# Layer-0 input normalisation: x and the gain columns laid out on the host, and the row scale spread across partitions by a ones-times-diagonal matmul

A Trainium2 kernel in raw Bass, reviewed for correctness before it was run.

## The reference

~~~python
import math
import jax, jax.numpy as jnp
from jax import lax
import numpy as np
D_MODEL = 1024
BATCH = 1
SEQ = 256
DEPTH = 2
N_MIXERS = 2
N_GLA_LAYERS = (DEPTH + 1) // 2
N_DIFF_LAYERS = DEPTH // 2
RMS_EPS = 1e-6
GLA_HEADS = 4
GLA_DK = D_MODEL // 2 // GLA_HEADS
GLA_DV = D_MODEL // GLA_HEADS
GLA_GATE_RANK = 16
GLA_TAU = 16.0
GLA_CHUNK = 64
GLA_QK = GLA_HEADS * GLA_DK
GLA_V = GLA_HEADS * GLA_DV
GLA_IN = 2 * GLA_QK + 2 * GLA_V + GLA_GATE_RANK
DIFF_HEADS = D_MODEL // 128
DIFF_DH = 64
DIFF_DV = 2 * DIFF_DH
DIFF_QK = 2 * DIFF_HEADS * DIFF_DH
DIFF_VW = DIFF_HEADS * DIFF_DV
DIFF_IN = 2 * DIFF_QK + DIFF_VW
ROPE_DIMS = DIFF_DH // 4
ROPE_THETA = 500000.0
Q_BLOCK = 128
PEER_HEADS = 8
PEER_NKEYS = 128
PEER_N_EXPERTS = PEER_NKEYS * PEER_NKEYS
PEER_DKEY = 128
PEER_TOPK = 16
PEER_TOKEN_BLOCK = 128
kernel_name = "hybrid_gla_diffattn_peer"
def rmsnorm(x, g):
    xf = x.astype(jnp.float32)
    y = xf * lax.rsqrt(jnp.mean(xf * xf, axis=-1, keepdims=True) + RMS_EPS)
    return (y * g.astype(jnp.float32)).astype(x.dtype)
def gla_mixer(h, w_in, w_gate_up, b_gate, g_norm, w_out):
    B, S, _ = h.shape
    nC = S // GLA_CHUNK
    proj = h @ w_in
    q, k, v, r, glr = jnp.split(
        proj, [GLA_QK, 2 * GLA_QK, 2 * GLA_QK + GLA_V, 2 * GLA_QK + 2 * GLA_V], axis=-1)
    glog = jax.nn.log_sigmoid((glr @ w_gate_up + b_gate).astype(jnp.float32)) / GLA_TAU
    def heads(t, d):
        return t.reshape(B, nC, GLA_CHUNK, GLA_HEADS, d).transpose(0, 3, 1, 2, 4)
    q = heads(q, GLA_DK) * (GLA_DK ** -0.5)
    k = heads(k, GLA_DK)
    v = heads(v, GLA_DV)
    cum = jnp.cumsum(heads(glog, GLA_DK), axis=3)
    last = cum[:, :, :, -1:, :]
    mid = cum[:, :, :, GLA_CHUNK // 2 - 1:GLA_CHUNK // 2, :]
    a = jnp.einsum('bhncd,bhnjd->bhncj', q * jnp.exp(cum - mid), k * jnp.exp(mid - cum))
    causal = jnp.tril(jnp.ones((GLA_CHUNK, GLA_CHUNK), dtype=bool))
    a = jnp.where(causal, a, 0.0)
    o_intra = jnp.einsum('bhncj,bhnjv->bhncv', a, v)
    kv = jnp.einsum('bhncd,bhncv->nbhdv', k * jnp.exp(last - cum), v)
    chunk_decay = jnp.exp(last[:, :, :, 0, :]).transpose(2, 0, 1, 3)
    def step(state, inp):
        dec, kv_c = inp
        return dec[..., None] * state + kv_c, state
    init = jnp.zeros((B, GLA_HEADS, GLA_DK, GLA_DV), kv.dtype)
    _, states = lax.scan(step, init, (chunk_decay, kv))
    o_inter = jnp.einsum('bhncd,nbhdv->bhncv', q * jnp.exp(cum), states)
    o = (o_intra + o_inter).transpose(0, 2, 3, 1, 4).reshape(B, S, GLA_HEADS, GLA_DV)
    o = rmsnorm(o, g_norm).reshape(B, S, GLA_V) * jax.nn.silu(r.astype(jnp.float32))
    return o.astype(h.dtype) @ w_out
def rope_partial(t, cos, sin):
    half = ROPE_DIMS // 2
    x1, x2, rest = t[..., :half], t[..., half:ROPE_DIMS], t[..., ROPE_DIMS:]
    return jnp.concatenate([x1 * cos - x2 * sin, x2 * cos + x1 * sin, rest], axis=-1).astype(t.dtype)
def diff_mixer(h, positions, w_in, lq1, lk1, lq2, lk2, g_norm, w_out, lambda_init):
    B, S, _ = h.shape
    nQ = S // Q_BLOCK
    proj = h @ w_in
    q, k, v = jnp.split(proj, [DIFF_QK, 2 * DIFF_QK], axis=-1)
    q = q.reshape(B, S, 2 * DIFF_HEADS, DIFF_DH)
    k = k.reshape(B, S, 2 * DIFF_HEADS, DIFF_DH)
    v = v.reshape(B, S, DIFF_HEADS, DIFF_DV)
    inv_freq = ROPE_THETA ** (-jnp.arange(0, ROPE_DIMS, 2, dtype=jnp.float32) / ROPE_DIMS)
    ang = positions.astype(jnp.float32)[..., None] * inv_freq
    cos, sin = jnp.cos(ang)[:, :, None, :], jnp.sin(ang)[:, :, None, :]
    q = rope_partial(q, cos, sin) * (DIFF_DH ** -0.5)
    k = rope_partial(k, cos, sin)
    q = q.reshape(B, S, DIFF_HEADS, 2, DIFF_DH)
    k = k.reshape(B, S, DIFF_HEADS, 2, DIFF_DH)
    lam = (jnp.exp(jnp.sum(lq1.astype(jnp.float32) * lk1.astype(jnp.float32)))
           - jnp.exp(jnp.sum(lq2.astype(jnp.float32) * lk2.astype(jnp.float32)))
           + lambda_init)
    qb = q.reshape(B, nQ, Q_BLOCK, DIFF_HEADS, 2, DIFF_DH).transpose(1, 0, 2, 3, 4, 5)
    key_idx = jnp.arange(S)
    def block(args):
        q_blk, i = args
        s = jnp.einsum('bqhmd,bkhmd->bhmqk', q_blk, k).astype(jnp.float32)
        q_idx = i * Q_BLOCK + jnp.arange(Q_BLOCK)
        mask = key_idx[None, :] <= q_idx[:, None]
        p = jax.nn.softmax(jnp.where(mask, s, -jnp.inf), axis=-1)
        attn = p[:, :, 0] - lam * p[:, :, 1]
        return jnp.einsum('bhqk,bkhv->bqhv', attn.astype(v.dtype), v)
    o = lax.map(block, (qb, jnp.arange(nQ)))
    o = o.transpose(1, 0, 2, 3, 4).reshape(B, S, DIFF_HEADS, DIFF_DV)
    o = rmsnorm(o, g_norm) * (1.0 - lambda_init)
    return o.reshape(B, S, DIFF_VW) @ w_out
def peer(h, w_query, sub_keys, expert_u, expert_v):
    B, S, D = h.shape
    tokens = h.reshape(-1, PEER_TOKEN_BLOCK, D)
    def block(x_blk):
        T = x_blk.shape[0]
        qry = (x_blk @ w_query).reshape(T, PEER_HEADS, 2, PEER_DKEY)
        scores = jnp.einsum('thpd,hpnd->thpn', qry, sub_keys).astype(jnp.float32)
        top_s, top_i = lax.top_k(scores, PEER_TOPK)
        cand_s = top_s[:, :, 0, :, None] + top_s[:, :, 1, None, :]
        cand_i = top_i[:, :, 0, :, None] * PEER_NKEYS + top_i[:, :, 1, None, :]
        cand_s = cand_s.reshape(T, PEER_HEADS, PEER_TOPK * PEER_TOPK)
        cand_i = cand_i.reshape(T, PEER_HEADS, PEER_TOPK * PEER_TOPK)
        best_s, best_pos = lax.top_k(cand_s, PEER_TOPK)
        idx = jnp.take_along_axis(cand_i, best_pos, axis=-1)
        gate = jax.nn.softmax(best_s, axis=-1)
        u = expert_u[idx]
        act = jax.nn.gelu(jnp.einsum('thkd,td->thk', u, x_blk), approximate=False)
        vsel = expert_v[idx]
        return jnp.einsum('thk,thkd->td', (gate * act).astype(vsel.dtype), vsel)
    return lax.map(block, tokens).reshape(B, S, D)
def setup_inputs(seed: int = 0) -> dict:
    key = jax.random.key(seed)
    ks = jax.random.split(key, 24)
    f32 = jnp.float32
    D = D_MODEL
    def nrm(k, shape, scale):
        return jax.random.normal(k, shape, f32) * scale
    x = jax.random.normal(ks[0], (BATCH, SEQ, D), f32)
    positions = jnp.broadcast_to(jnp.arange(SEQ, dtype=jnp.int32)[None, :], (BATCH, SEQ))
    return {
        "x": x,
        "positions": positions,
        "norm_mix": 1.0 + nrm(ks[1], (DEPTH, D), 0.02),
        "norm_ffn": 1.0 + nrm(ks[2], (DEPTH, D), 0.02),
        "norm_final": 1.0 + nrm(ks[3], (D,), 0.02),
        "gla_w_in": nrm(ks[4], (N_GLA_LAYERS, D, GLA_IN), D ** -0.5),
        "gla_w_gate_up": nrm(ks[5], (N_GLA_LAYERS, GLA_GATE_RANK, GLA_QK), GLA_GATE_RANK ** -0.5),
        "gla_b_gate": nrm(ks[6], (N_GLA_LAYERS, GLA_QK), 0.1),
        "gla_norm": 1.0 + nrm(ks[7], (N_GLA_LAYERS, GLA_HEADS, GLA_DV), 0.02),
        "gla_w_out": nrm(ks[8], (N_GLA_LAYERS, GLA_V, D), GLA_V ** -0.5),
        "diff_w_in": nrm(ks[9], (N_DIFF_LAYERS, D, DIFF_IN), D ** -0.5),
        "diff_lambda_q1": nrm(ks[10], (N_DIFF_LAYERS, DIFF_DH), 0.1),
        "diff_lambda_k1": nrm(ks[11], (N_DIFF_LAYERS, DIFF_DH), 0.1),
        "diff_lambda_q2": nrm(ks[12], (N_DIFF_LAYERS, DIFF_DH), 0.1),
        "diff_lambda_k2": nrm(ks[13], (N_DIFF_LAYERS, DIFF_DH), 0.1),
        "diff_norm": 1.0 + nrm(ks[14], (N_DIFF_LAYERS, DIFF_HEADS, DIFF_DV), 0.02),
        "diff_w_out": nrm(ks[15], (N_DIFF_LAYERS, DIFF_VW, D), DIFF_VW ** -0.5),
        "peer_w_query": nrm(ks[16], (DEPTH, D, PEER_HEADS * 2 * PEER_DKEY), D ** -0.5),
        "peer_sub_keys": nrm(ks[17], (DEPTH, PEER_HEADS, 2, PEER_NKEYS, PEER_DKEY), PEER_DKEY ** -0.5),
        "peer_u": nrm(ks[18], (DEPTH, PEER_N_EXPERTS, D), D ** -0.5),
        "peer_v": nrm(ks[19], (DEPTH, PEER_N_EXPERTS, D), PEER_HEADS ** -0.5),
    }
def reference(x, positions, norm_mix, norm_ffn, norm_final,
              gla_w_in, gla_w_gate_up, gla_b_gate, gla_norm, gla_w_out,
              diff_w_in, diff_lambda_q1, diff_lambda_k1, diff_lambda_q2, diff_lambda_k2,
              diff_norm, diff_w_out,
              peer_w_query, peer_sub_keys, peer_u, peer_v):
    h = x
    for i in range(DEPTH):
        hn = rmsnorm(h, norm_mix[i])
        j = i // N_MIXERS
        if i % N_MIXERS == 0:
            mix = gla_mixer(hn, gla_w_in[j], gla_w_gate_up[j], gla_b_gate[j],
                            gla_norm[j], gla_w_out[j])
        else:
            lambda_init = 0.8 - 0.6 * math.exp(-0.3 * i)
            mix = diff_mixer(hn, positions, diff_w_in[j], diff_lambda_q1[j], diff_lambda_k1[j],
                             diff_lambda_q2[j], diff_lambda_k2[j], diff_norm[j], diff_w_out[j],
                             lambda_init)
        h = h + mix.astype(h.dtype)
        ff = peer(rmsnorm(h, norm_ffn[i]), peer_w_query[i], peer_sub_keys[i], peer_u[i], peer_v[i])
        h = h + ff.astype(h.dtype)
    return rmsnorm(h, norm_final)
_drawn_inputs = setup_inputs
def setup_inputs(seed=0):
    import zlib
    import numpy as np
    out = dict(_drawn_inputs(seed))
    spreads = {}
    factors = {'norm_final': 3.006, 'diff_lambda_q1': 6.422, 'diff_norm': 3.406}
    for name, (base, spread) in spreads.items():
        noise = np.random.default_rng([zlib.crc32(name.encode()), seed]).standard_normal(out[name].shape)
        drawn = base * np.exp(spread * noise) if base else spread * noise
        out[name] = __import__('jax').numpy.asarray(drawn.astype(out[name].dtype))
    for name, factor in factors.items():
        out[name] = (out[name] * factor).astype(out[name].dtype)
    return out
~~~

## The kernel before

This version passed the check below.

Parts that the change does not touch are left out, as marked.

~~~python
import math
from contextlib import ExitStack
import numpy as np
import concourse.bass as bass
from concourse import mybir
P = 128
D = 1024
KD = D // P
SEQ = 256
NT = SEQ // P
EPS = 1e-6
NEG = -3.0e38
BANK = 512
GH, GDK, GDV, GCH, GRANK, GTAU = 4, 128, 256, 64, 16, 16.0
NCH = SEQ // GCH
DH, DDH, DDV = 8, 64, 128
ROPE, THETA = 16, 500000.0
PH, NK, TOPK = 8, 128, 16
HP = 2 * PH
SLOTS = PH * TOPK
PICKS = NT * SLOTS
NEXP = NK * NK
DIAGS = 8
LIST = 2 * TOPK
LISTS = SLOTS // LIST
TILES = 2 * NT
ROWS = TILES * SLOTS
FILL_NS = 1000
START = (0, 128, 256, 384)
BASE = (134, 262)
FINAL = 434
LANDED = 4
AHEAD = 7
TICKS = ROWS + LANDED + 4
IN_T, IN_STEP, TURN = 5, 0.65, 1.5
HEAD = 3
IN_END = [IN_T + KD * IN_STEP * (b + 1) + (TURN if b > 3 else 0) for b in range(6)]
ATT_T = IN_END[5] + TURN
NORM_O = ATT_T + (DH + 1) * HEAD + 1
OUT_T = NORM_O + 3
OUT_END = [OUT_T + 1 + KD * IN_STEP * (b + 1) for b in range(2)]
FFN_T = OUT_END[1] + 1
Q_T, Q_STEP = FFN_T + 4.5, 0.3
Q_END = [Q_T + 4 * KD * Q_STEP * (b + 1) for b in range(4)]
SEARCH_T, PAIR_T = Q_END[0] + 3, 16
SEARCH = [0, 6, 28, 50, 66, 84, 100, 112] + [t + SEARCH_T + PAIR_T * b for t in BASE for b in range(LISTS)]
SEARCH[10], SEARCH[11] = BASE[1] + 2, BASE[1] + IN_END[1] + 2
GATE_LAG, SETTLE_FIRST = 4, 8
ADD_T, HN2_T = (8, 10), 12
QUERY_T, QUERY_TICKS = {2: 10, 3: 22, 4: 38, 5: 56, 6: 74, 7: 90}, 14
TURN2_T = 16
UNITS = (("q", 0), ("q", 1), ("k", 0), ("k", 1), ("v", 0), ("v", 1), ("r", 0), ("r", 1), ("v", 2), ("out", 0),
# ... lines 53 to 67 left out
GROUPS = groups()
SUM_T = [first + size + LANDED + j for first, size in GROUPS for j in range(size)]
WBLK = KD * 512
A_Q, A_K, A_V, A_R, A_HX, A_KEYT = 24576, 25600, 26624, 28672, 28672, 30720
A_WQ = 8192
A_AT, A_ST, A_KN = (2560, 0), (3072, 512, 1536), 4096
A_QRY, A_SC = 2560, (3072, 3584, 0, 512)
A_HN, A_CAND, A_EQ = 26624, 28672, 29184
A_TS, A_TI, A_TIF, A_BS, A_BP, A_PAF, A_IJ, A_SM, A_GG = 24576, 24832, 25088, 25344, 25472, 25600, 25856, 26112, 26128
A_PA = A_TI
A_HALF = (0, 2048, 16384, 18432)
A_GAIN, A_DV, A_KT, A_KEYT1, A_FINAL = 22528, 26624, 28672, 30720, 30720
ROW = 2 * D
EARLY = ("spare", "raw0", "raw1", 6144, 4096, "work0", "work1", "work2", "work3")
LATE = (8192, 10240, 12288, 14336, 20480, "spare", "raw0", "raw1", 6144, 4096)
def homes():
    home, turn, before, last, used = [], [], [], {}, {}
    for n in range(ROWS):
        at = EARLY[n % len(EARLY)] if n < SLOTS else LATE[(n - SLOTS) % len(LATE)]
        home.append(at)
        turn.append(used.get(at, 0))
        before.append(last.get(at, -1))
        used[at], last[at] = used.get(at, 0) + 1, n
    return home, turn, before
HOME, TURNS, BEFORE = homes()
def trunk_kernel(nc, x, positions, norm_mix, norm_ffn, norm_final,
                 gla_in, gla_low, gla_w_gate_up, gla_b_gate, gla_norm, gla_out,
                 diff_in, lq1, lk1, lq2, lk2, diff_norm, diff_out,
                 peer_query, peer_keys_t, peer_uv, out):
    f32, f32r, bf16 = mybir.dt.float32, mybir.dt.float32r, mybir.dt.bfloat16
    i32, u32 = mybir.dt.int32, mybir.dt.uint32
    ALU, ACT, AX = mybir.AluOpType, mybir.ActivationFunctionType, mybir.AxisListType
    ctx = ExitStack()
    with ctx:
        def sb(name, shape, dt=f32):
            return ctx.enter_context(nc.sbuf_tensor(name, shape, dt))
        sems = {}
        def S(name):
            if name not in sems:
                sems[name] = ctx.enter_context(nc.semaphore(name))
            return sems[name]
        arena = sb("arena", [P, 32768])
        h = sb("h", [P, NT, D])
        hnT = sb("hnT", [P, NT, KD, P])
        raw = sb("raw", [P, 4, D])
        ident = sb("ident", [P, P])
        iota = sb("iota", [P, TOPK])
        causalT = sb("causalT", [P, P])
        causal_add = sb("causal_add", [P, P])
        hrows = sb("hrows", [P, NT, D])
        gains = sb("gains", [P, 36])
        gain_rows = sb("gain_rows", [36, P])
        stat = sb("stat", [P, 64])
        gate_up = hrows[0:GRANK, 1, 0:GH * GDK]
        gate_low = hrows[0:GRANK, 1, GH * GDK:GH * GDK + SEQ]
        pos_i = sb("pos_i", [P, NT], i32)
        w_glr = sb("w_glr", [P, KD, GRANK])
        g_e3 = sb("g_e3", [P, D])
        work = sb("work", [P, 8 * D])
        rt = sb("rt", [P, 576])
        spare = sb("spare", [P, ROW])
        bank_all = ctx.enter_context(nc.psum_tensor("banks", [P, 8 * BANK], f32))
        def bank(b, n=1):
            return bank_all[:, b * BANK:(b + n) * BANK]
        def ar(off, n):
            return arena[:, off:off + n]
        def unit_bank(kind, n):
            return 4 + (UNITS.index((kind, n)) + 1) % 4
        G_MIX, G_GLA, G_DIFF, G_BG, N_GAINS = 0, 16, 24, 32, 36
        ST_SS, ST_V, ST_Y, ST_T, ST_DEC = 0, 8, 16, 24, 32
        words = hnT[:].rearrange("p m k t -> p (m k t)")
        dots, acts, weights, places = (words[:, k * PICKS:(k + 1) * PICKS] for k in range(4))
        diags = g_e3
        def x1(unit, off=0, n=D):
            return work[:, unit * D + off:unit * D + off + n]
        X_HX, X_T, X_Q, X_K, X_QT, X_S, X_P, X_TMP = range(8)
        X_ATT, X_O, X_SQ, X_QRY, X_SC, X_CAND, X_EQ = X_HX, X_Q, X_K, X_Q, X_QT, X_P, X_HX
        def scores_of(b):
            return ar(A_SC[b], 512)
        def pair(n):
            at = HOME[n]
            if at in ("raw0", "raw1"):
                return raw[:].rearrange("p u d -> p (u d)")[:, int(at[3:]) * ROW:(int(at[3:]) + 1) * ROW]
            if at == "spare":
                return spare[:]
# ... lines 153 to 159 left out
        def wait_landed(engine, n):
            engine.wait_ge(S(f"pair_loaded_{HOME[n]}"), 16 * (TURNS[n] + 1))
        g_z, g_t, g_cum, g_x = (raw[:, u, :] for u in range(4))
        g_e1, g_e4, g_e2 = g_z, g_t, g_x
        g_ones = hrows[:, 0, :]
        block = ctx.enter_context(nc.Block())
        @block.sync
        def _(sp):
            for m in range(NT):
                sp.dma_start(h[:, m, :], x[0, m * P:(m + 1) * P, :]).then_inc(S(f"x{m}_loaded"), 16)
            sp.wait_ge(S("small_loaded"), 16 * 5)
            for half, loaded in ((0, "win_top_loaded"), (1, "win_bottom_loaded")):
                c0 = half * WBLK // 2
                sp.dma_start(ar(c0, WBLK // 2), gla_in[0][:, c0:c0 + WBLK // 2]).then_inc(S(loaded), 16)
            for j, lq in enumerate((lq1, lk1, lq2, lk2)):
                sp.dma_start(rt[:, 256 + 64 * j:256 + 64 * j + DDH], lq.broadcast_to([P, DDH])
                             ).then_inc(S("lam_loaded"), 16)
            sp.wait_ge(S("gate_done"), 1)
            sp.dma_start(hrows[:, 1, :], norm_ffn[0].rearrange("(a n) -> a n", a=1).broadcast_to([P, D])
                         ).then_inc(S("gffn_loaded"), 16)
            sp.dma_start(ar(A_KEYT, HP * P), peer_keys_t[0]).then_inc(S("keys_loaded"), 16)
            for blk in range(4):
                sp.wait_ge(S(("v_done", "r_done")[blk // 2]), NT + blk % 2 + 1)
                sp.dma_start(ar(A_WQ + blk * WBLK, WBLK), peer_query[0, blk]).then_inc(S(f"wq_loaded{blk}"), 16)
            sp.wait_ge(S("scores_done"), 4 * NT)
            sp.dma_start(ar(A_KEYT1, HP * P), peer_keys_t[1]).then_inc(S("keys1_loaded"), 16)
            sp.dma_start(ar(A_GAIN, D), norm_ffn[1].rearrange("(a n) -> a n", a=1).broadcast_to([P, D])
                         ).then_inc(S("gffn1_loaded"), 16)
            def load_halves(m, first, w, blocks):
                for j in range(2 * blocks):
                    n = 24 * m + first + j
                    if n == 0:
                        sp.wait_ge(S("listed"), NT * LISTS)
                    elif n > 3:
                        sp.wait_ge(S("half_used"), n - 3)
                    c0 = j % 2 * WBLK // 2
                    sp.dma_start(ar(A_HALF[n % 4], WBLK // 2), w[j // 2][:, c0:c0 + WBLK // 2]
                                 ).then_inc(S(f"half_loaded{n % 4}"), 16)
            for m in range(NT):
                load_halves(m, 0, diff_in, 6)
                load_halves(m, 12, diff_out, 2)
                load_halves(m, 16, peer_query[1], 4)
            sp.wait_ge(S("ffn1_rows"), NT)
            sp.dma_start(ar(A_GAIN, D), norm_final.rearrange("(a n) -> a n", a=1).broadcast_to([P, D])
                         ).then_inc(S("gfinal_loaded"), 16)
            for m in range(NT):
                sp.wait_ge(S("out_ready"), m + 1)
                sp.dma_start(out[0, m * P:(m + 1) * P, :], ar(A_FINAL + m * D, D)).then_inc(S("out_stored"), 16)
            sp.wait_ge(S("out_stored"), 16 * NT)
        @block.gpsimd
        def _(pool):
            pool.memset(ident[:], 0.0).then_inc(S("const0"), 1)
            pool.wait_ge(S("const0"), 1)
            pool.affine_select(out=ident[:], in_=ident[:], compare_op=ALU.not_equal, fill=1.0,
                               base=0, pattern=[[-1, P]], channel_multiplier=1
                               ).then_inc(S("ident_ready"), 1)
            pool.dma_start(w_glr[:].rearrange("p k n -> p (k n)"), gla_low).then_inc(S("glr_loaded"), 16)
            for m in range(NT):
                pool.wait_ge(S(f"x{m}_loaded"), 16)
            pool.wait_ge(S("small_loaded"), 16 * 5)
            for blk in range(1, 6):
                pool.dma_start(ar(blk * WBLK, WBLK), gla_in[blk]).then_inc(S(f"win_loaded{blk}"), 16)
            for blk in range(2):
                pool.dma_start(work[:, blk * WBLK:(blk + 1) * WBLK], gla_out[blk]).then_inc(S(f"wout_loaded{blk}"), 16)
            pool.memset(causalT[:], 1.0).then_inc(S("const0"), 1)
            pool.memset(causal_add[:], 0.0).then_inc(S("const0"), 1)
            pool.iota(iota[:], [[1, TOPK]], base=0, channel_multiplier=0,
                      allow_small_or_imprecise_dtypes=True).then_inc(S("const"), 1)
            pool.wait_ge(S("const0"), 3)
            pool.affine_select(out=causalT[:], in_=causalT[:], compare_op=ALU.is_ge, fill=0.0,
                               base=0, pattern=[[1, P]], channel_multiplier=-1
                               ).then_inc(S("const1"), 1)
            pool.affine_select(out=causal_add[:], in_=causal_add[:], compare_op=ALU.is_ge, fill=NEG,
                               base=0, pattern=[[-1, P]], channel_multiplier=1
                               ).then_inc(S("const"), 1)
            pool.wait_ge(S("const1"), 1)
            pool.memset(causalT[0:GCH, GCH:P], 0.0).then_inc(S("const"), 1)
            table = peer_uv.rearrange("l e d -> (l e) d")
            for n in range(ROWS):
                if n % LIST == 0:
                    pool.wait_ge(S("listed"), n // LIST + 1)
                if n == EARLY.index(4096):
                    pool.wait_ge(S("kv_done"), 3)
                if n == EARLY.index("work0"):
                    pool.wait_ge(S("out_done"), 3)
                if n == EARLY.index("work2"):
                    pool.wait_ge(S("out_done"), 4)
                if n == SLOTS:
                    pool.wait_ge(S("scores_done"), 4 * NT)
                if BEFORE[n] >= 0:
                    pool.wait_ge(S("v_used"), BEFORE[n] + 1)
                o = n % PICKS
                pool.indirect_dma_start(
                    pair(n), None, table,
                    bass.IndirectOffsetOnAxis(ap=places[:, o:o + 1].bitcast(u32), axis=0)
                    ).then_inc(S(f"pair_loaded_{HOME[n]}"), 16)
        @block.tensor
        def _(pe):
            pe.wait_ge(S("ident_ready"), 1)
            pe.wait_ge(S("small_loaded"), 16 * 5)
            nc.tensor.transpose(bank(7)[:, 0:N_GAINS], gain_rows[:], ident[0:N_GAINS, 0:N_GAINS]
                                ).then_inc(S("gains_transposed"), 1)
            def hx_transposes():
                for m, b in ((0, 0), (0, 1), (1, 0), (0, 2), (1, 1), (0, 3), (1, 2), (1, 3)):
                    if b == 0:
                        pe.wait_ge(S(f"hx{m}_ready"), 1)
                    for k in (2 * b, 2 * b + 1):
                        last = nc.tensor.transpose(
                            bank_all[:, k * SEQ + m * P:k * SEQ + (m + 1) * P],
                            ar(A_HX + m * D + k * P, P), ident[:])
                    if m:
                        last.then_inc(S("hx_transposed"), 1)
            def unit(kind, n):
                u = UNITS.index((kind, n))
                if u >= 4:
                    pe.wait_ge(S(f"{UNITS[u - 4][0]}_out"), UNITS[u - 4][1] + 1)
                return bank(unit_bank(kind, n))
            def gate_inner():
                pe.wait_ge(S("glr_loaded"), 16)
                for k in range(KD):
                    pe.wait_ge(S(("hnT_act", "hnT_dve")[k // 2 % 2]), k // 4 * 2 + k % 2 + 1)
                    last = nc.tensor.matmul(bank(4)[0:GRANK, 0:SEQ].rearrange("p (m t) -> p m t", m=NT), w_glr[:, k, :],
                                            hnT[:, :, k, :], start=(k == 0), stop=(k == KD - 1))
                last.then_inc(S("gate_inner_done"), 1)
            def gate():
                pe.wait_ge(S("gate_low_ready"), 1)
                for hh in range(GH):
                    last = nc.tensor.matmul(bank_all[:, hh * SEQ:(hh + 1) * SEQ],
                                            gate_up[:, hh * GDK:(hh + 1) * GDK], gate_low, start=True, stop=True)
                last.then_inc(S("gate_done"), 1)
            def turned_heads(kind, n, beside=None):
                blk = "qk".index(kind)
                if n == 0 and blk:
                    pe.wait_ge(S(f"win_loaded{blk}"), 16)
                dst = unit(kind, n)
                for j in range(2):
                    for k in range(KD):
                        if n == 0 and blk == 0 and j == 0 and k % 4 == 0:
                            pe.wait_ge(S("win_bottom_loaded" if k else "win_top_loaded"), 16)
                        w = ar(blk * WBLK + k * 512 + (2 * n + j) * P, P)
                        last = nc.tensor.matmul(dst[:, j * SEQ:(j + 1) * SEQ].rearrange("p (m t) -> p m t", m=NT), w,
                                                hnT[:, :, k, :], start=(k == 0), stop=(k == KD - 1))
                    if j == 0 and beside:
                        beside()
                last.then_inc(S(f"{kind}_done"), 1)
            def rows(kind, n, beside={}):
                m, half = n // 2, n % 2
                dst = unit(kind, n)
# ... lines 308 to 316 left out
                for k in range(KD):
                    if kind == "out":
                        pe.wait_ge(S(("oT_low", "oT_high")[k // 4]), 4 * m + k % 4 + 1)
                    last = nc.tensor.matmul(dst, hnT[:, m, k, :], w[:, k * 512:(k + 1) * 512],
                                            start=(k == 0), stop=(k == KD - 1))
                    if k == KD - 1:
# ... lines 323 to 338 left out
            def gla_kv(n):
# ... lines 340 to 352 left out
                last.then_inc(S("kv_done"), 1)
            def gla_out(m):
                pe.wait_ge(S("aT_ready"), m + 1)
                pe.wait_ge(S("states_ready"), 2 * m + 1)
# ... lines 357 to 382 left out
            def hn2_transposes(m):
                for k in range(KD):
# ... lines 385 to 388 left out
                    if k % 4 == 3:
                        last.then_inc(S("hn2_transposed"), 1)
            def query(m, b, beside=None):
                pe.wait_ge(S(f"wq_loaded{b}"), 16)
                pe.wait_ge(S("hn2T_ready"), 2 * m + 2)
# ... lines 394 to 434 left out
            def block1(t, dst):
                nonlocal halves
                for k in range(KD):
# ... lines 438 to 443 left out
                    if k % (KD // 2) == KD // 2 - 1:
                        last.then_inc(S("half_used"), 1)
                        halves += 1
            def turn(src, b, done):
                for k in range(KD):
                    last = nc.tensor.transpose(bank_all[:, b * BANK + k * P:b * BANK + (k + 1) * P],
# ... lines 450 to 532 left out
            def scores1(m, b):
                pe.wait_ge(S("keys1_loaded"), 16)
                pe.wait_ge(S("qry1_evicted"), 4 * m + b + 1)
                for g in range(4 * b, 4 * b + 4):
                    last = nc.tensor.matmul(bank(4 + b)[:, g % 4 * P:(g % 4 + 1) * P], x1(X_QRY, g * P, P),
                                            ar(A_KEYT1 + g * P, P), start=True, stop=True)
                last.then_inc(S("scores1_done"), 1)
            def query1(m, b, t):
# ... lines 541 to 543 left out
                for g in range(4):
                    for k in range(KD):
                        at(t + Q_STEP * (KD * g + k + 1))
                        w = A_HALF[(halves + k // (KD // 2)) % 4] + k % (KD // 2) * 512 + g * P
                        last = nc.tensor.matmul(bank(4 + b)[:, g * P:(g + 1) * P], ar(w, P), x1(X_T, k * P, P),
                                                start=(k == 0), stop=(k == KD - 1))
                    if g == 0 and b:
                        scores1(m, b - 1)
                last.then_inc(S("half_used"), 2)
                halves += 2
            def first_query():
                hn2_transposes(0)
                query(0, 0)
            hx_transposes()
            gate_inner()
            turned_heads("q", 0, gate)
            turned_heads("q", 1)
            turned_heads("k", 0)
            turned_heads("k", 1)
            rows("v", 0)
            gla_scores()
            rows("v", 1)
            rows("r", 0, {3: lambda: gla_kv(0), 5: lambda: gla_out(0)})
            rows("r", 1)
            rows("v", 2, {1: lambda: o_transposes(0)})
            rows("out", 0)
            rows("out", 1)
            rows("v", 3, {0: lambda: gla_kv(1), 3: first_query, 4: lambda: scores(0, 0)})
            rows("r", 2, {3: lambda: gla_kv(2)})
            rows("r", 3, {5: lambda: gla_out(1)})
            query(0, 1)
            o_transposes(1)
            scores(0, 1)
            rows("out", 2)
            rows("out", 3)
            at(QUERY_T[2])
            query(0, 2)
# ... lines 581 to 587 left out
            at(QUERY_T[7] + QUERY_TICKS + 2)
            scores(1, 3)
            for m in range(NT):
                layer1(m)
            at(TICKS)
        @block.scalar
        def _(act):
            A = nc.scalar.activation
            sl = S("small_loaded")
            for r0, src in ((0, norm_mix.rearrange("l (c p) -> (l c) p", p=P)),
                            (G_GLA, gla_norm[0].rearrange("h (c p) -> (h c) p", p=P)),
                            (G_DIFF, diff_norm[0]),
                            (G_BG, gla_b_gate.rearrange("l (c p) -> (l c) p", p=P))):
                act.dma_start(gain_rows[r0:r0 + src.shape[0], :], src).then_inc(sl, 16)
            act.dma_start(gate_up, gla_w_gate_up[0]).then_inc(sl, 16)
            act.dma_start(pos_i[:], positions.rearrange("o (m p) -> p (o m)", p=P),
                          allow_slow_non_contiguous=True).then_inc(S("pos_loaded"), 16)
            def root(n, width):
                act.wait_ge(S("mean_ready"), n)
                A(stat[:, ST_T:ST_T + width], stat[:, ST_V:ST_V + width], ACT.Sqrt).then_inc(S("root_ready"), 1)
            def hx_rows():
                act.preload_act_table(ACT.Sqrt)
                act.wait_ge(S("x0_loaded"), 16)
                A(ar(A_HX, D), h[:, 0, :], ACT.Square, accum_out=stat[:, ST_SS:ST_SS + 1]
                  ).then_inc(S("squares_summed"), 1)
                act.wait_ge(S("gains_transposed"), 1)
                A(gains[:], bank(7)[:, 0:N_GAINS], ACT.Copy).then_inc(S("gains_ready"), 1)
                root(1, NT)
                act.wait_ge(S("scale_ready"), 1)
                A(ar(A_HX + D, D), h[:, 1, :], ACT.Copy, scale=stat[:, ST_Y + 1:ST_Y + 2]).then_inc(S("hx1_ready"), 1)
            def hx_turned():
                act.wait_ge(S("gains_ready"), 1)
                for k in (0, 1, 4, 5):
                    act.wait_ge(S("hx_transposed"), k // 2 + 1)
                    A(hnT[:, :, k, :], bank_all[:, k * SEQ:(k + 1) * SEQ].rearrange("p (m t) -> p m t", m=NT), ACT.Copy,
                      scale=gains[:, G_MIX + k:G_MIX + k + 1]).then_inc(S("hnT_act"), 1)
            def gate_low_out():
                act.wait_ge(S("gate_inner_done"), 1)
                A(gate_low, bank(4)[0:GRANK, 0:SEQ], ACT.Copy).then_inc(S("gate_low_ready"), 1)
            def unit_out(kind, n, dst, function=ACT.Copy, scale=1.0):
                act.wait_ge(S(f"{kind}_done"), n + 1)
                A(dst, bank(unit_bank(kind, n)), function, scale=scale).then_inc(S(f"{kind}_out"), 1)
            def q_out(n):
                unit_out("q", n, ar(A_Q + n * 512, 512), scale=GDK ** -0.5)
            def k_out(n):
                unit_out("k", n, ar(A_K + n * 512, 512))
# ... lines 634 to 650 left out
            def gla_exp():
                act.wait_ge(S("act_chain"), 1)
                A(g_t, g_t, ACT.Exp, scale=-1.0).then_inc(S("act_chain"), 1)
            def gla_ln():
                act.wait_ge(S("act_chain"), 2)
                A(g_t, g_t, ACT.Ln, bias=1.0).then_inc(S("ln_ready"), 1)
            def gla_exps():
                act.wait_ge(S("x1_ready"), 1)
                A(g_e1, g_x, ACT.Exp, scale=1 / GTAU).then_inc(S("exps_ready"), 1)
                act.wait_ge(S("exps_ready"), 1)
                A(g_e2, g_x, ACT.Exp, scale=-1 / GTAU).then_inc(S("exps_ready"), 1)
                A(g_e3[:], g_cum, ACT.Exp, scale=1 / GTAU).then_inc(S("exps_ready"), 1)
                last_cum = g_cum.rearrange("p (g c) -> p g c", c=GCH)[:, :, GCH - 1]
                A(stat[:, ST_DEC:ST_DEC + GH * NCH], last_cum, ACT.Exp, scale=1 / GTAU).then_inc(S("exps_ready"), 1)
                act.wait_ge(S("x2_ready"), 1)
                A(g_e4, g_t, ACT.Exp, scale=1 / GTAU).then_inc(S("exps_ready"), 1)
            def gla_keys():
                act.wait_ge(S("kn_transposed"), 1)
                A(ar(A_KN, 1024), bank(2, 2), ACT.Copy).then_inc(S("kn_ready"), 1)
            def squared(m):
                return ar(A_HN + D, D) if m else raw[:, 0, :]
# ... lines 672 to 681 left out
            def o_turned(m, ks):
                for k in ks:
                    act.wait_ge(S("o_transposed"), 2 * m + k // 4 + 1)
                    A(hnT[:, m, k, :], bank_all[:, k * P:(k + 1) * P], ACT.Copy,
                      scale=gains[:, G_GLA + k:G_GLA + k + 1]).then_inc(S(("oT_low", "oT_high")[k // 4]), 1)
            def squares2(m):
                act.wait_ge(S("out_out"), 2 * m + 2)
# ... lines 689 to 691 left out
            def hn2_turned(m, half):
                act.wait_ge(S("hn2_transposed"), 2 * m + half + 1)
                A(ar(A_HN + m * D + half * 512, 512), bank(2 + half), ACT.Copy).then_inc(S("hn2T_ready"), 1)
            def sincos():
                act.wait_ge(S("angles_ready"), 1)
# ... lines 697 to 726 left out
            def at(t):
                nonlocal ticks, acted, raised
                while ticks < int(t):
# ... lines 730 to 735 left out
                    ticks += 1
            def evicted(dst, src, done, scale=1.0):
                A(dst, src, ACT.Copy, scale=scale).then_inc(S(done), 1)
            def gained1(turned, m, b, gain, done):
                act.wait_ge(S(turned), m + 1)
# ... lines 741 to 777 left out
            def layer1(m):
# ... lines 779 to 782 left out
                at(t + 3)
                gained1("mix_turned", m, 4, G_MIX + KD, "mix_T")
                for b in range(6):
                    at(t + IN_END[b])
# ... lines 787 to 792 left out
                act.wait_ge(S("k_turned"), m + 1)
                A(ar(A_KT, DH * SEQ).rearrange("p (h k) -> p h k", k=SEQ)[:, :, m * P:(m + 1) * P],
                  bank(6, 2).rearrange("p (h k) -> p h k", k=P), ACT.Copy).then_inc(S("k_T"), 1)
                diff(m, t + ATT_T)
                at(t + OUT_T)
                gained1("o1_turned", m, 6, G_DIFF, "o1_T")
                at(t + FFN_T)
                act.wait_ge(S("out1_added"), 2 * (m + 1))
# ... lines 801 to 807 left out
                    evicted(x1(X_QRY, b * 512, 512), bank(4 + b), "qry1_evicted")
                    at(t + Q_END[b] + 2)
                    act.wait_ge(S("scores1_done"), 4 * m + b + 1)
                    evicted(x1(X_SC, b * 512, 512), bank(4 + b), "sc1_evicted")
            def rows_copied():
                act.wait_ge(S("ffn1_rows"), NT)
                act.wait_ge(S("sc1_evicted"), 4 * NT)
                A(bank(6, 2), hrows[:, NT - 1, :], ACT.Copy).then_inc(S("rows_copied"), 1)
            hx_rows()
            hx_turned()
            gate_low_out()
            sincos()
            gla_abs()
            gla_exp()
            lam_exps()
            q_out(0)
            gla_ln()
            q_out(1)
            gla_exps()
# ... lines 827 to 879 left out
        def _(dve):
            V = nc.vector
            chain = 0
            def link(ins):
                nonlocal chain
                chain += 1
                ins.then_inc(S("dve_chain"), 1)
                dve.wait_ge(S("dve_chain"), chain)
            def rsqrt(ss, v, y, t, n, width, roots):
# ... lines 889 to 891 left out
                dve.wait_ge(S("root_ready"), roots)
                link(V.reciprocal(stat[:, y:y + n], stat[:, t:t + n]))
                link(V.scalar_tensor_tensor(out=stat[:, t:t + n], in0=stat[:, y:y + n], scalar=-0.5,
                                            in1=stat[:, y:y + n], op0=ALU.mult, op1=ALU.mult))
                link(V.tensor_tensor(stat[:, t:t + n], stat[:, t:t + n], stat[:, v:v + n], ALU.mult))
                V.scalar_tensor_tensor(out=stat[:, y:y + n], in0=stat[:, t:t + n], scalar=1.5,
                                       in1=stat[:, y:y + n], op0=ALU.add, op1=ALU.mult).then_inc(S("scale_ready"), 1)
                dve.wait_ge(S("scale_ready"), roots)
            def hx_rows():
                dve.wait_ge(S("x1_loaded"), 16)
                link(V.tensor_tensor_reduce(out=ar(A_HX + D, D), in0=h[:, 1, :], in1=h[:, 1, :], scale=1.0,
                                            scalar=0.0, op0=ALU.mult, op1=ALU.add,
                                            accum_out=stat[:, ST_SS + 1:ST_SS + 2]))
                dve.wait_ge(S("squares_summed"), 1)
                rsqrt(ST_SS, ST_V, ST_Y, ST_T, NT, D, 1)
                V.tensor_scalar(ar(A_HX, D), h[:, 0, :], stat[:, ST_Y:ST_Y + 1], None, ALU.mult
                                ).then_inc(S("hx0_ready"), 1)
            def hx_turned():
                dve.wait_ge(S("gains_ready"), 1)
                for k in (2, 3, 6, 7):
                    dve.wait_ge(S("hx_transposed"), k // 2 + 1)
                    V.tensor_scalar(hnT[:, :, k, :], bank_all[:, k * SEQ:(k + 1) * SEQ].rearrange("p (m t) -> p m t", m=NT),
                                    gains[:, G_MIX + k:G_MIX + k + 1], None, ALU.mult).then_inc(S("hnT_dve"), 1)
            def chunked(ap):
                return ap.rearrange("p (g c) -> p g c", c=GCH)
            def gla_z():
                dve.wait_ge(S("gate_done"), 1)
                for hh in range(GH):
                    last = V.tensor_scalar(g_z[:, hh * SEQ:(hh + 1) * SEQ], bank_all[:, hh * SEQ:(hh + 1) * SEQ],
                                           gains[:, G_BG + hh:G_BG + hh + 1], None, ALU.add)
                last.then_inc(S("z_ready"), 1)
            def gla_ones():
                link(V.memset(g_ones, 1.0))
                link(V.memset(chunked(g_ones)[:, :, 0], 0.0))
            def gla_scan():
                dve.wait_ge(S("z_ready"), 1)
                dve.wait_ge(S("ln_ready"), 1)
                link(V.scalar_tensor_tensor(out=g_z, in0=g_z, scalar=0.0, in1=g_t, op0=ALU.min, op1=ALU.subtract))
                link(V.tensor_tensor_scan(g_cum, g_ones, g_z, 0.0, ALU.mult, ALU.add))
            def gla_arguments():
                c = chunked(g_cum)
# ... lines 933 to 945 left out
            def gla_causal():
                for m in range(NT):
                    link(V.memset(ar(A_AT[m], GH * P), 0.0))
                dve.wait_ge(S("const"), 3)
                for m in range(NT):
                    dve.wait_ge(S("aT_done"), m + 1)
                    for hh in range(GH):
                        last = V.copy_predicated(ar(A_AT[m] + hh * P, P), causalT[:].bitcast(i32),
                                                 bank_all[:, (m * GH + hh) * P:(m * GH + hh + 1) * P])
                    last.then_inc(S("aT_ready"), 1)
            def gla_state(n):
# ... lines 957 to 979 left out
            def o_turned(m):
                for k in range(KD // 2, KD):
                    dve.wait_ge(S("o_transposed"), 2 * m + 2)
                    V.tensor_scalar(hnT[:, m, k, :], bank_all[:, k * P:(k + 1) * P], gains[:, G_GLA + k:G_GLA + k + 1],
                                    None, ALU.mult).then_inc(S("oT_high"), 1)
            def add_out(m, half):
                n = 2 * m + half
# ... lines 987 to 1034 left out
            def minus_lambda():
                dve.wait_ge(S("lam_exps"), 1)
                link(V.tensor_tensor(stat[:, 61:62], stat[:, 50:51], stat[:, 51:52], ALU.subtract))
                link(V.tensor_scalar(stat[:, 61:62], stat[:, 61:62], lam_init, -1.0, ALU.add, ALU.mult))
            def rope(src, m):
                v = x1(src).rearrange("p (g d) -> p g d", d=DDH)
                a, b = v[:, :, 0:8], v[:, :, 8:16]
# ... lines 1042 to 1159 left out
            def search(tile, b):
# ... lines 1161 to 1165 left out
                def used(ns):
                    nonlocal spent
                    spent += ns
                    at(min(t + spent / FILL_NS, latest))
                def two_rounds(n, ns, src, top, idx):
                    for r in range(2):
                        for kind in range(3 if r == 0 else 2):
# ... lines 1173 to 1296 left out
            search(2, 3)
            turned(1, 1)
            attended(1)
            for b in range(LISTS):
                search(3, b)
            at(FINAL)
            final(0)
            at(TICKS)
            final(1)
_INS = ["x", "positions", "norm_mix", "norm_ffn", "norm_final",
        "gla_in", "gla_low", "gla_w_gate_up", "gla_b_gate", "gla_norm", "gla_out",
        "diff_in", "diff_lambda_q1", "diff_lambda_k1", "diff_lambda_q2", "diff_lambda_k2",
        "diff_norm", "diff_out", "peer_query", "peer_keys_t", "peer_uv"]
_OUTS = [((1, SEQ, D), "float32")]
def kernel(**inputs):
    import numpy as _np
    import concourse.bacc as _bacc
    from concourse import mybir as _mybir
    from concourse.bass_utils import run_bass_kernel_spmd as _run
    nc = _bacc.Bacc("TRN2", target_bir_lowering=False, num_devices=1, dynamic_dma_scratch_size=4096)
    arrays, args = {}, []
    def blocks(w):
        return w.reshape(KD, P, -1, 512).transpose(2, 1, 0, 3).reshape(-1, P, WBLK)
    w_in = inputs["gla_w_in"][0]
    inputs["gla_in"] = blocks(w_in[:, 0:6 * 512])
    inputs["gla_low"] = w_in[:, 6 * 512:].reshape(KD, P, GRANK).transpose(1, 0, 2).reshape(P, KD * GRANK)
    inputs["gla_out"] = blocks(inputs["gla_w_out"][0])
    inputs["diff_in"] = blocks(inputs["diff_w_in"][0])
    inputs["diff_out"] = blocks(inputs["diff_w_out"][0])
    inputs["peer_query"] = _np.stack([blocks(w) for w in inputs["peer_w_query"]])
    inputs["peer_uv"] = _np.concatenate([inputs["peer_u"], inputs["peer_v"]], axis=2)
    inputs["peer_keys_t"] = _np.transpose(inputs["peer_sub_keys"], (0, 4, 1, 2, 3)).reshape(2, P, HP * NK)
    for name in _INS:
        a = _np.ascontiguousarray(inputs[name])
        arrays[f"in_{name}_dram"] = a
        args.append(nc.dram_tensor(f"in_{name}_dram", a.shape, _mybir.dt.from_np(a.dtype), kind="ExternalInput").ap())
    for i, (shape, dtype) in enumerate(_OUTS):
        dt = _mybir.dt.from_np(_np.dtype(dtype))
        args.append(nc.dram_tensor(f"out_{i}_dram", shape, dt, kind="ExternalOutput").ap())
    trunk_kernel(nc, *args)
    r = _run(nc, [arrays], core_ids=[0])
    return r.results[0]["out_0_dram"]
~~~

## The change

The start of the kernel no longer normalises x row-wise and turns it on the tensor engine. The host supplies x already turned (`x_t`), loaded straight into `hnT`, and the gains already as columns (`gains_t`). The two reciprocal-root scales are put on diagonals and multiplied by a matrix of ones, so that bank 7 holds each token's scale on every partition. The vector engine then applies gain and scale to `hnT` in place. This removes sixteen transposes, the gain transpose and their evictions from the head of the critical path.

~~~diff
--- before.py
+++ after.py
@@ -89,11 +89,11 @@
         before.append(last.get(at, -1))
         used[at], last[at] = used.get(at, 0) + 1, n
     return home, turn, before
 HOME, TURNS, BEFORE = homes()
-def trunk_kernel(nc, x, positions, norm_mix, norm_ffn, norm_final,
-                 gla_in, gla_low, gla_w_gate_up, gla_b_gate, gla_norm, gla_out,
-                 diff_in, lq1, lk1, lq2, lk2, diff_norm, diff_out,
+def trunk_kernel(nc, x, x_t, gains_t, positions, norm_ffn, norm_final,
+                 gla_in, gla_low, gla_w_gate_up, gla_out,
+                 diff_in, lq1, lk1, lq2, lk2, diff_out,
                  peer_query, peer_keys_t, peer_uv, out):
     f32, f32r, bf16 = mybir.dt.float32, mybir.dt.float32r, mybir.dt.bfloat16
     i32, u32 = mybir.dt.int32, mybir.dt.uint32
     ALU, ACT, AX = mybir.AluOpType, mybir.ActivationFunctionType, mybir.AxisListType
@@ -115,9 +115,8 @@
         causalT = sb("causalT", [P, P])
         causal_add = sb("causal_add", [P, P])
         hrows = sb("hrows", [P, NT, D])
         gains = sb("gains", [P, 36])
-        gain_rows = sb("gain_rows", [36, P])
         stat = sb("stat", [P, 64])
         gate_up = hrows[0:GRANK, 1, 0:GH * GDK]
         gate_low = hrows[0:GRANK, 1, GH * GDK:GH * GDK + SEQ]
         pos_i = sb("pos_i", [P, NT], i32)
@@ -132,9 +131,9 @@
         def ar(off, n):
             return arena[:, off:off + n]
         def unit_bank(kind, n):
             return 4 + (UNITS.index((kind, n)) + 1) % 4
-        G_MIX, G_GLA, G_DIFF, G_BG, N_GAINS = 0, 16, 24, 32, 36
+        G_MIX, G_GLA, G_DIFF, G_BG = 0, 16, 24, 32
         ST_SS, ST_V, ST_Y, ST_T, ST_DEC = 0, 8, 16, 24, 32
         words = hnT[:].rearrange("p m k t -> p (m k t)")
         dots, acts, weights, places = (words[:, k * PICKS:(k + 1) * PICKS] for k in range(4))
         diags = g_e3
@@ -166,9 +165,9 @@
         @block.sync
         def _(sp):
             for m in range(NT):
                 sp.dma_start(h[:, m, :], x[0, m * P:(m + 1) * P, :]).then_inc(S(f"x{m}_loaded"), 16)
-            sp.wait_ge(S("small_loaded"), 16 * 5)
+            sp.dma_start(hnT[:].rearrange("p m k t -> p (m k t)"), x_t).then_inc(S("xt_loaded"), 16)
             for half, loaded in ((0, "win_top_loaded"), (1, "win_bottom_loaded")):
                 c0 = half * WBLK // 2
                 sp.dma_start(ar(c0, WBLK // 2), gla_in[0][:, c0:c0 + WBLK // 2]).then_inc(S(loaded), 16)
             for j, lq in enumerate((lq1, lk1, lq2, lk2)):
@@ -213,11 +212,10 @@
             pool.affine_select(out=ident[:], in_=ident[:], compare_op=ALU.not_equal, fill=1.0,
                                base=0, pattern=[[-1, P]], channel_multiplier=1
                                ).then_inc(S("ident_ready"), 1)
             pool.dma_start(w_glr[:].rearrange("p k n -> p (k n)"), gla_low).then_inc(S("glr_loaded"), 16)
-            for m in range(NT):
-                pool.wait_ge(S(f"x{m}_loaded"), 16)
-            pool.wait_ge(S("small_loaded"), 16 * 5)
+            pool.wait_ge(S("xt_loaded"), 16)
+            pool.wait_ge(S("small_loaded"), 16 * 2)
             for blk in range(1, 6):
                 pool.dma_start(ar(blk * WBLK, WBLK), gla_in[blk]).then_inc(S(f"win_loaded{blk}"), 16)
             for blk in range(2):
                 pool.dma_start(work[:, blk * WBLK:(blk + 1) * WBLK], gla_out[blk]).then_inc(S(f"wout_loaded{blk}"), 16)
@@ -254,36 +252,29 @@
                     bass.IndirectOffsetOnAxis(ap=places[:, o:o + 1].bitcast(u32), axis=0)
                     ).then_inc(S(f"pair_loaded_{HOME[n]}"), 16)
         @block.tensor
         def _(pe):
-            pe.wait_ge(S("ident_ready"), 1)
-            pe.wait_ge(S("small_loaded"), 16 * 5)
-            nc.tensor.transpose(bank(7)[:, 0:N_GAINS], gain_rows[:], ident[0:N_GAINS, 0:N_GAINS]
-                                ).then_inc(S("gains_transposed"), 1)
-            def hx_transposes():
-                for m, b in ((0, 0), (0, 1), (1, 0), (0, 2), (1, 1), (0, 3), (1, 2), (1, 3)):
-                    if b == 0:
-                        pe.wait_ge(S(f"hx{m}_ready"), 1)
-                    for k in (2 * b, 2 * b + 1):
-                        last = nc.tensor.transpose(
-                            bank_all[:, k * SEQ + m * P:k * SEQ + (m + 1) * P],
-                            ar(A_HX + m * D + k * P, P), ident[:])
-                    if m:
-                        last.then_inc(S("hx_transposed"), 1)
+            def scale_rows():
+                pe.wait_ge(S("scale_diags"), NT)
+                for m in range(NT):
+                    last = nc.tensor.matmul(bank(7)[:, m * P:(m + 1) * P], ar(A_HX + NT * P, P), ar(A_HX + m * P, P),
+                                            start=True, stop=True)
+                last.then_inc(S("scale_spread"), 1)
             def unit(kind, n):
                 u = UNITS.index((kind, n))
                 if u >= 4:
                     pe.wait_ge(S(f"{UNITS[u - 4][0]}_out"), UNITS[u - 4][1] + 1)
                 return bank(unit_bank(kind, n))
             def gate_inner():
                 pe.wait_ge(S("glr_loaded"), 16)
                 for k in range(KD):
-                    pe.wait_ge(S(("hnT_act", "hnT_dve")[k // 2 % 2]), k // 4 * 2 + k % 2 + 1)
+                    pe.wait_ge(S("hnT_ready"), k + 1)
                     last = nc.tensor.matmul(bank(4)[0:GRANK, 0:SEQ].rearrange("p (m t) -> p m t", m=NT), w_glr[:, k, :],
                                             hnT[:, :, k, :], start=(k == 0), stop=(k == KD - 1))
                 last.then_inc(S("gate_inner_done"), 1)
             def gate():
                 pe.wait_ge(S("gate_low_ready"), 1)
+                pe.wait_ge(S("small_loaded"), 16 * 2)
                 for hh in range(GH):
                     last = nc.tensor.matmul(bank_all[:, hh * SEQ:(hh + 1) * SEQ],
                                             gate_up[:, hh * GDK:(hh + 1) * GDK], gate_low, start=True, stop=True)
                 last.then_inc(S("gate_done"), 1)
@@ -553,9 +544,9 @@
                 halves += 2
             def first_query():
                 hn2_transposes(0)
                 query(0, 0)
-            hx_transposes()
+            scale_rows()
             gate_inner()
             turned_heads("q", 0, gate)
             turned_heads("q", 1)
             turned_heads("k", 0)
@@ -593,13 +584,9 @@
         @block.scalar
         def _(act):
             A = nc.scalar.activation
             sl = S("small_loaded")
-            for r0, src in ((0, norm_mix.rearrange("l (c p) -> (l c) p", p=P)),
-                            (G_GLA, gla_norm[0].rearrange("h (c p) -> (h c) p", p=P)),
-                            (G_DIFF, diff_norm[0]),
-                            (G_BG, gla_b_gate.rearrange("l (c p) -> (l c) p", p=P))):
-                act.dma_start(gain_rows[r0:r0 + src.shape[0], :], src).then_inc(sl, 16)
+            act.dma_start(gains[:], gains_t).then_inc(sl, 16)
             act.dma_start(gate_up, gla_w_gate_up[0]).then_inc(sl, 16)
             act.dma_start(pos_i[:], positions.rearrange("o (m p) -> p (o m)", p=P),
                           allow_slow_non_contiguous=True).then_inc(S("pos_loaded"), 16)
             def root(n, width):
@@ -607,21 +594,12 @@
                 A(stat[:, ST_T:ST_T + width], stat[:, ST_V:ST_V + width], ACT.Sqrt).then_inc(S("root_ready"), 1)
             def hx_rows():
                 act.preload_act_table(ACT.Sqrt)
                 act.wait_ge(S("x0_loaded"), 16)
-                A(ar(A_HX, D), h[:, 0, :], ACT.Square, accum_out=stat[:, ST_SS:ST_SS + 1]
+                A(raw[:, 0, :], h[:, 0, :], ACT.Square, accum_out=stat[:, ST_SS:ST_SS + 1]
                   ).then_inc(S("squares_summed"), 1)
-                act.wait_ge(S("gains_transposed"), 1)
-                A(gains[:], bank(7)[:, 0:N_GAINS], ACT.Copy).then_inc(S("gains_ready"), 1)
                 root(1, NT)
-                act.wait_ge(S("scale_ready"), 1)
-                A(ar(A_HX + D, D), h[:, 1, :], ACT.Copy, scale=stat[:, ST_Y + 1:ST_Y + 2]).then_inc(S("hx1_ready"), 1)
-            def hx_turned():
-                act.wait_ge(S("gains_ready"), 1)
-                for k in (0, 1, 4, 5):
-                    act.wait_ge(S("hx_transposed"), k // 2 + 1)
-                    A(hnT[:, :, k, :], bank_all[:, k * SEQ:(k + 1) * SEQ].rearrange("p (m t) -> p m t", m=NT), ACT.Copy,
-                      scale=gains[:, G_MIX + k:G_MIX + k + 1]).then_inc(S("hnT_act"), 1)
+                act.wait_ge(sl, 16 * 2)
             def gate_low_out():
                 act.wait_ge(S("gate_inner_done"), 1)
                 A(gate_low, bank(4)[0:GRANK, 0:SEQ], ACT.Copy).then_inc(S("gate_low_ready"), 1)
             def unit_out(kind, n, dst, function=ACT.Copy, scale=1.0):
@@ -813,9 +791,8 @@
                 act.wait_ge(S("ffn1_rows"), NT)
                 act.wait_ge(S("sc1_evicted"), 4 * NT)
                 A(bank(6, 2), hrows[:, NT - 1, :], ACT.Copy).then_inc(S("rows_copied"), 1)
             hx_rows()
-            hx_turned()
             gate_low_out()
             sincos()
             gla_abs()
             gla_exp()
@@ -897,22 +874,27 @@
                 V.scalar_tensor_tensor(out=stat[:, y:y + n], in0=stat[:, t:t + n], scalar=1.5,
                                        in1=stat[:, y:y + n], op0=ALU.add, op1=ALU.mult).then_inc(S("scale_ready"), 1)
                 dve.wait_ge(S("scale_ready"), roots)
             def hx_rows():
+                link(V.memset(ar(A_HX + NT * P, P), 1.0))
                 dve.wait_ge(S("x1_loaded"), 16)
-                link(V.tensor_tensor_reduce(out=ar(A_HX + D, D), in0=h[:, 1, :], in1=h[:, 1, :], scale=1.0,
+                link(V.tensor_tensor_reduce(out=raw[:, 1, :], in0=h[:, 1, :], in1=h[:, 1, :], scale=1.0,
                                             scalar=0.0, op0=ALU.mult, op1=ALU.add,
                                             accum_out=stat[:, ST_SS + 1:ST_SS + 2]))
                 dve.wait_ge(S("squares_summed"), 1)
                 rsqrt(ST_SS, ST_V, ST_Y, ST_T, NT, D, 1)
-                V.tensor_scalar(ar(A_HX, D), h[:, 0, :], stat[:, ST_Y:ST_Y + 1], None, ALU.mult
-                                ).then_inc(S("hx0_ready"), 1)
+                dve.wait_ge(S("ident_ready"), 1)
+                for m in range(NT):
+                    V.tensor_scalar(ar(A_HX + m * P, P), ident[:], stat[:, ST_Y + m:ST_Y + m + 1], None, ALU.mult
+                                    ).then_inc(S("scale_diags"), 1)
             def hx_turned():
-                dve.wait_ge(S("gains_ready"), 1)
-                for k in (2, 3, 6, 7):
-                    dve.wait_ge(S("hx_transposed"), k // 2 + 1)
-                    V.tensor_scalar(hnT[:, :, k, :], bank_all[:, k * SEQ:(k + 1) * SEQ].rearrange("p (m t) -> p m t", m=NT),
-                                    gains[:, G_MIX + k:G_MIX + k + 1], None, ALU.mult).then_inc(S("hnT_dve"), 1)
+                dve.wait_ge(S("small_loaded"), 16 * 2)
+                dve.wait_ge(S("xt_loaded"), 16)
+                dve.wait_ge(S("scale_spread"), 1)
+                spread = bank(7)[:, 0:SEQ].rearrange("p (m t) -> p m t", m=NT)
+                for k in range(KD):
+                    V.scalar_tensor_tensor(out=hnT[:, :, k, :], in0=hnT[:, :, k, :], scalar=gains[:, G_MIX + k:G_MIX + k + 1],
+                                           in1=spread, op0=ALU.mult, op1=ALU.mult).then_inc(S("hnT_ready"), 1)
             def chunked(ap):
                 return ap.rearrange("p (g c) -> p g c", c=GCH)
             def gla_z():
                 dve.wait_ge(S("gate_done"), 1)
@@ -1302,12 +1284,12 @@
             at(FINAL)
             final(0)
             at(TICKS)
             final(1)
-_INS = ["x", "positions", "norm_mix", "norm_ffn", "norm_final",
-        "gla_in", "gla_low", "gla_w_gate_up", "gla_b_gate", "gla_norm", "gla_out",
+_INS = ["x", "x_t", "gains_t", "positions", "norm_ffn", "norm_final",
+        "gla_in", "gla_low", "gla_w_gate_up", "gla_out",
         "diff_in", "diff_lambda_q1", "diff_lambda_k1", "diff_lambda_q2", "diff_lambda_k2",
-        "diff_norm", "diff_out", "peer_query", "peer_keys_t", "peer_uv"]
+        "diff_out", "peer_query", "peer_keys_t", "peer_uv"]
 _OUTS = [((1, SEQ, D), "float32")]
 def kernel(**inputs):
     import numpy as _np
     import concourse.bacc as _bacc
@@ -1325,8 +1307,11 @@
     inputs["diff_out"] = blocks(inputs["diff_w_out"][0])
     inputs["peer_query"] = _np.stack([blocks(w) for w in inputs["peer_w_query"]])
     inputs["peer_uv"] = _np.concatenate([inputs["peer_u"], inputs["peer_v"]], axis=2)
     inputs["peer_keys_t"] = _np.transpose(inputs["peer_sub_keys"], (0, 4, 1, 2, 3)).reshape(2, P, HP * NK)
+    inputs["x_t"] = inputs["x"][0].reshape(NT, P, KD, P).transpose(3, 0, 2, 1).reshape(P, NT * KD * P)
+    rows = [inputs[n].reshape(-1, P) for n in ("norm_mix", "gla_norm", "diff_norm", "gla_b_gate")]
+    inputs["gains_t"] = _np.concatenate(rows, axis=0).T
     for name in _INS:
         a = _np.ascontiguousarray(inputs[name])
         arrays[f"in_{name}_dram"] = a
         args.append(nc.dram_tensor(f"in_{name}_dram", a.shape, _mybir.dt.from_np(a.dtype), kind="ExternalInput").ap())
~~~

## The check

The check is the build for the chip, then a run in the instruction-level simulator with its race detector on. The run must end, and the outputs must be finite and agree with the reference within bounds. The ways it can end:

A. it passes
B. a data race: two accesses to the same memory (SBUF, PSUM or DRAM) that nothing orders, a PSUM bank conflict among them
C. a semaphore race: a wait that different increments can meet, or an increment or clear that is not ordered with a wait and can change what the wait sees
D. deadlock or hang: instructions wait on each other for ever, whether the build finds the cycle, the simulator stops, or the run times out
E. NaN or inf turns up in an output or on the way
F. wrong values: finite, but they differ from the reference by more than the check allows
G. a read of memory that was never written or still holds another tile's data, or an access out of bounds
H. the build refuses the kernel: no space, an operand or instruction that the hardware rules do not allow, or a check of the builder such as low-precision accumulation
I. the chip stops the program with an error

## The review, before the run

**Bank 7, the first suspicion.** `scale_rows` writes columns 0–255, and the DVE reads them as `spread` in all eight passes. The next writer is unit `("k", 0)`: index 2, bank 4 + 3 = 7. `unit()` waits for nothing while `u < 4`.
- `gate_inner` runs earlier on PE and waits `hnT_ready` up to `k + 1` = 8, so all eight reads have finished before k0 writes.
- While the DVE reads bank 7, PE writes only bank 4.
- Banks 0–3 no longer hold transposes, so `gate` finds them free.
- Two `start=True` matmuls share bank 7. The second clears written-bits only, and nothing accumulates there.

**hnT.** The DMA counts `xt_loaded` to 16. The DVE waits for that before its in-place pass, and PE reads slice k only after `hnT_ready >= k + 1`. The DVE makes eight increments in order, each on a disjoint slice. Later ACT and DVE writes in `o_turned` follow PE work that already depends on these.

**Diagonals and ones.** They occupy 28672–29055, clear of the weight blocks, which end at 24576.
- The memset is linked, so the DVE has seen it finish before the diagonals are written.
- PE waits `scale_diags >= NT` = 2, and there are two increments.
- The diagonals read `ident` after `ident_ready`, and `stat` after the `scale_ready` wait inside `rsqrt`.
- `A_R` shares the address. ACT writes it after `r_done`, which follows `scale_rows` on PE.

**ident on PE.** The explicit wait is gone. Later transposes are ordered through Pool → `ident_ready` → DVE → `scale_diags` → PE.

**small_loaded.** It now counts gains and `gate_up`, 32 in all. The waits in Pool, PE `gate`, ACT and DVE all ask for 32, the full sum. ACT waits before any use of `gains`; the DVE waits in `hx_turned`, ahead of `gla_z`. The SP write over `hrows[:, 1, :]` follows `gate_done`, and `gate` itself waits for the `gate_up` load.

**Scratch moved to raw.** ACT's squares go to `raw[:, 0, :]`, which is later `g_z`. The DVE writes that after having waited `squares_summed`. The DVE's reduce goes to `raw[:, 1, :]`, which is later `g_t`. That reduce is linked, and ACT's later use depends on DVE results.

**h.** ACT's square waits `x0_loaded` and the DVE waits `x1_loaded`. `squares_summed` and `mean_ready` carry each fact to the other engine, so dropping Pool's x waits leaves nothing open.

**Deadlock.** Pool makes `ident` and issues the `gla_low` load before its new waits. SP issues `x_t` without a wait, and ACT issues its loads first. There is no cycle. The removed semaphores (`hx_transposed`, `gains_ready`, `hnT_act` and so on) have no visible waiter left.

**Layouts.**
- `x[0]` becomes [m, t, k, p], then transpose(3, 0, 2, 1) gives [p, m, k, t], the order of `hnT`; both sides are 128 × 2048.
- The gain rows are 16 + 8 + 8 + 4 = 36, at offsets 0, 16, 24 and 32, matching `G_MIX`, `G_GLA`, `G_DIFF` and `G_BG`.
- `_INS` matches the new parameter list position by position.

**Operands.** `scalar_tensor_tensor` takes one SBUF tensor, one PSUM tensor and a [P,1] SBUF scalar. That respects the limit of one PSUM tensor input to a VectorE instruction on the Trainium skill's PSUM page. `hnT[:, :, k, :]` and `spread` are both [128, 2, 128]. SBUF use and the semaphore count both fall.

**Numerics.** out[i, j] = Σ 1 · diag[k, j] = y[j], one nonzero term in fp32. The product (x·gain)·y replaces (x·y)·gain, a difference of rounding only. It could flip a near tie in the expert choice, but the arithmetic elsewhere has the same noise.

**Least trust.** Bank 7, reused by k0 with no wait of its own, is the riskiest place; the full count in `gate_inner` closes it. What remains is a stale reference in the parts left out, such as an old `small_loaded` count of 80 or a removed parameter.

A 93%, B 2%, C 1%, D 1%, E 0.5%, F 1%, G 0.5%, H 1%, I 0%.
Forecast: A.

## The result

The version passed the check. It also gave the right result on a Trainium2 chip.

## Why

The check passed, and the version also gave the right result on a Trainium2 chip. No earlier attempt and no run with a part left out is shown. The run therefore confirms the whole, and the account of each place below is a reading of the code.

**Bank 7.** PE fills columns 0 to 255 in `scale_rows`. The DVE reads them as `spread` in eight passes.
- The next writer in the printed PE order is `turned_heads("k", 0)`: `UNITS` index 2 gives bank 4 + 3 % 4 = 7.
- `unit()` adds no wait there, because it waits only when `u >= 4`.
- The order comes from `gate_inner`, which stands earlier in PE's program and asks for `hnT_ready` at `k + 1`, up to 8. Each DVE pass adds one, so all eight reads are over before PE gets to k0. During the passes PE writes only bank 4.
- If `gate_inner` had waited for fewer than eight passes, nothing printed before k0 would have covered the last reads of bank 7.

**hnT, written by a DMA and then in place.** The DVE waits `xt_loaded` at 16, the full count of that one transfer, before its first pass. PE reads slice k after `hnT_ready` reaches k + 1, and the slices are disjoint. Without the `xt_loaded` wait the pass could read bytes that had not landed; `scale_spread` says nothing about that load.

**small_loaded.** The old count was five transfers; the new one is two, `gains` and `gate_up`. Every printed waiter asks for `16 * 2`: Pool, PE in `gate`, ACT at the end of `hx_rows`, and the DVE in `hx_turned`.
- The two loads share a semaphore, so only the full 32 says that both have landed. A wait at 16 could be met by increments of either load, or by some of each.
- A wait left at `16 * 5` would never have ended.

**The region at `A_HX`.** Diagonals and ones take 28672 to 29055. The memset of ones is linked, and each diagonal adds one to `scale_diags`, for which PE waits at `NT`, that is 2. `A_R` starts at the same address. The lines that evict r are left out, but they need the product of the r units, which PE runs after `scale_rows`.

**Scratch in `raw`.** ACT's squares go to `raw[:, 0, :]`, later `g_z`. The DVE waits `squares_summed` before it goes on to `gla_z`. The DVE's own reduce goes to `raw[:, 1, :]` and is linked.

**ident on PE.** The direct wait is gone, yet later transposes are still ordered. The DVE waits `ident_ready` before it makes the diagonals, and PE waits `scale_diags`.

**Layout.** `reshape(NT, P, KD, P).transpose(3, 0, 2, 1)` gives [p, m, k, t], which is the order of `hnT`. Columns of `spread` are m * 128 + t, and the scale of token t in tile m sits on partition t of `ST_Y + m`. The four gain arrays give 16 + 8 + 8 + 4 = 36 rows, in the order of `G_MIX`, `G_GLA`, `G_DIFF` and `G_BG`. Swapped axes would have given finite wrong values.

**Numerics.** Each element of the product is a sum with one term that is not zero, so the sum adds nothing but zeros to the scale. Gain and scale are now multiplied in the other order.

**Not settled.** No error figure and no timing is shown, so neither the size of the rounding difference nor any gain in speed is known. Which of the orderings above are necessary was not run.

## On a chip

A simulator pass leaves open whether a chip's own timing and fp32 arithmetic give the same outcome; for this version a Trainium2 run also gave the right result. The Trainium skill's PSUM page says that two engines in one bank and quadrant at once raise an error and can give wrong data; the code keeps PE in bank 4 while the DVE reads bank 7. That one correct run covers every timing is supported by nothing shown.

## The review in hindsight

The forecast was right. The deciding step was the one on bank 7. The review worked out that `("k", 0)` lands there, saw that `unit()` waits for nothing, and then found the order elsewhere: "`gate_inner` runs earlier on PE and waits `hnT_ready` up to `k + 1` = 8". Stopping at the missing wait would have led to B.

The recount of `small_loaded` mattered as much, because no wait at the old total of 80 could stay: Pool's moved to 32, SP's and PE's opening wait went, and PE in `gate`, ACT and the DVE gained waits at 32.

One step is looser than the rest: "ACT's later use depends on DVE results", said of `raw[:, 1, :]`, quotes no line. The printed support is `gate_low_out`, which ACT runs before `gla_abs` and `gla_exp`: it waits `gate_inner_done`, which PE gives after `hnT_ready` has reached 8, and the DVE makes those passes after its linked reduce. `gla_abs` itself is among the lines left out. The result bears the step out.

## What to carry to other kernels

When a producer moves to another bank or buffer, find the next writer of that place on each engine, in program order, and look for the wait that covers the last read, which may stand in an earlier function on the same engine. When the number of transfers on a shared DMA semaphore changes, recount every wait on it: only the full total says that all the data has landed. When a direct wait is dropped, write down the chain through other engines that replaces it. When a layout moves to the host, carry one index through the reshape and transpose to the place where the kernel reads it.
